# A change to a kernel

A Trainium2 kernel in raw Bass. Each change is traced through the code before it is run; then its result is given, and at the end why.

## The inputs

From the reference program:

~~~python
D_MODEL = 1024
BATCH = 1
SEQ = 256
DEPTH = 1
C_CONV = D_MODEL
K_CONV = 31
HEAD_DIM = 64
N_HEADS = D_MODEL // HEAD_DIM
N_KV_HEADS = N_HEADS // 8
GROUP = N_HEADS // N_KV_HEADS
WINDOW = 128
Q_BLOCK = 128
N_EXPERTS = 32
TOP_K = 4
D_FF = D_MODEL
SWIGLU_LIMIT = 7.0
SWIGLU_ALPHA = 1.702
MOE_BLOCK = 128
EPS = 1e-5
N_GLU = 2 * C_CONV
N_Q = N_HEADS * HEAD_DIM
N_KV = N_KV_HEADS * HEAD_DIM
N_GATE = 2 * D_MODEL
N_IN = N_GLU + N_Q + 2 * N_KV + N_GATE
kernel_name = "hybrid_conformer_swa_sink_alibi_moe"
_drawn_inputs = setup_inputs
def setup_inputs(seed: int = 0) -> dict:
    key = jax.random.key(seed)
    ks = jax.random.split(key, 26)
    f = jnp.float32
    nrm = lambda k, shape, s: jax.random.normal(k, shape, f) * s
    D, F, E = D_MODEL, D_FF, N_EXPERTS
    return {
        "x": nrm(ks[0], (BATCH, SEQ, D), 1.0),
        "g_mix": 1.0 + nrm(ks[1], (D,), 0.05),
        "w_in": nrm(ks[2], (D, N_IN), D ** -0.5),
        "b_in": nrm(ks[3], (N_IN,), 0.02),
        "conv_w": nrm(ks[4], (K_CONV, C_CONV), K_CONV ** -0.5),
        "conv_b": nrm(ks[5], (C_CONV,), 0.02),
        "conv_ln_g": 1.0 + nrm(ks[6], (C_CONV,), 0.05),
        "conv_ln_b": nrm(ks[7], (C_CONV,), 0.02),
        "w_conv_out": nrm(ks[8], (C_CONV, D), C_CONV ** -0.5),
        "b_conv_out": nrm(ks[9], (D,), 0.02),
        "attn_sinks": nrm(ks[10], (N_HEADS,), 0.5),
        "w_attn_out": nrm(ks[11], (N_Q, D), N_Q ** -0.5),
        "b_attn_out": nrm(ks[12], (D,), 0.02),
        "w_out": nrm(ks[13], (D, D), D ** -0.5),
        "g_ffn": 1.0 + nrm(ks[14], (D,), 0.05),
        "w_router": nrm(ks[15], (D, E), D ** -0.5),
        "b_router": nrm(ks[16], (E,), 0.01),
        "w_gate": nrm(ks[17], (E, D, F), D ** -0.5),
        "b_gate": nrm(ks[18], (E, F), 0.02),
        "w_up": nrm(ks[19], (E, D, F), D ** -0.5),
        "b_up": nrm(ks[20], (E, F), 0.02),
        "w_down": nrm(ks[21], (E, F, D), F ** -0.5),
        "b_down": nrm(ks[22], (E, D), 0.02),
        "g_final": 1.0 + nrm(ks[23], (D,), 0.05),
    }
def setup_inputs(seed=0):
    import zlib
    import numpy as np
    out = dict(_drawn_inputs(seed))
    spreads = {}
    factors = {'conv_ln_b': 3.074, 'b_gate': 6.501, 'b_up': 8.0, 'b_down': 6.139}
    for name, (base, spread) in spreads.items():
        noise = np.random.default_rng([zlib.crc32(name.encode()), seed]).standard_normal(out[name].shape)
        drawn = base * np.exp(spread * noise) if base else spread * noise
        out[name] = __import__('jax').numpy.asarray(drawn.astype(out[name].dtype))
    for name, factor in factors.items():
        out[name] = (out[name] * factor).astype(out[name].dtype)
    return out
~~~

## The kernel

This version passes the check below. Parts that the changes do not touch are left out, as marked.

~~~python
import concourse.bass as bass
from concourse import mybir
from contextlib import ExitStack
P = 128
D = 1024
T = 256
TT = T // P
C = D // P
KTAPS = 31
HD = 64
NH = 16
GROUP = 8
NE = 32
TOPK = 4
CAP = 64
# ... lines 16 to 21 left out
EXTRA = T * TOPK // CAP - 1
PASSES = T // CAP
# ... lines 24 to 26 left out
COLS = PIECE // C
KPP = PIECE // D
N_GLU, N_Q, N_KV = 2 * D, D, 2 * 2 * HD
GLU_COLS = [off + COLS * i for i in range(D // COLS) for off in (0, D)]
IN_COLS = GLU_COLS + [N_GLU + COLS * i for i in range((N_Q + N_KV + 2 * D) // COLS)]
NZ = len(IN_COLS)
N_GLUP = len(GLU_COLS)
N_QP = N_Q // COLS
KV_PIECE = N_GLUP + N_QP
GATE0 = KV_PIECE + 1
# ... lines 37 to 52 left out
VROWS = _row
def build(nc, t_in, out):
# ... lines 55 to 57 left out
    X = mybir.AxisListType.X
    ctx = ExitStack()
    with ctx:
        def sb(name, shape, dt=f32):
            return ctx.enter_context(nc.sbuf_tensor(name, shape, dt))
        def sem(name):
            return ctx.enter_context(nc.semaphore(name))
        ring = sb("ring", [P, SLOTS, PIECE])
        x = sb("x_tok", [P, TT, D])
        xh = sb("x_normed", [P, TT, D])
        hT = sb("hT", [P, C, T])
        u = sb("u_padded", [P, C, KTAPS - 1 + T])
# ... lines 70 to 88 stand in the diff
        before = sb("strictly_before", [P, P], bf16)
        ndist = sb("minus_distance", [P, 2 * P])
        iota = sb("slot_iota", [P, 2, CAP])
        sinks = sb("sinks", [P, NH])
        brt = sb("b_router", [P, NE])
        wrt = sb("w_router", [P, C, NE])
# ... lines 95 to 98 left out
        smax = sb("softmax_max", [P, 2, 4])
        sneg = sb("softmax_minus_max", [P, 2, 2, 4])
# ... lines 101 to 117 stand in the diff
        def over(t, off, *dims):
            flat = t[:].rearrange("p a b -> p (a b)") if len(t.shape) == 3 else t[:]
            n = 1
            for d in dims:
                n *= d
            ap = flat[:, off:off + n]
            if len(dims) == 2:
                ap = ap.rearrange("p (a b) -> p a b", a=dims[0])
            if len(dims) == 3:
                ap = ap.rearrange("p (a b c) -> p a b c", a=dims[0], b=dims[1])
            return ap
        cen = cv
        sq = over(u, 0, C, T)
        glu_work = sigb[:].rearrange("p a b c -> p (a b c)")
# ... lines 132 to 139 stand in the diff
        actT, xg, xT, yb = over(gates, 2048, 4, 2, CAP), over(gates, 2560, 512), over(gates, 3072, 4, 2, CAP), over(gates, 3584, 512)
        bdown = over(cv, 0, D)
        sel = over(cv, 1024, TT, CAP)
        selw = over(cv, 1152, TT, 2 * CAP)
        swT = over(cv, 1408, TT, P)
        bsel = over(cv, 1664, CAP)
        bgate, bup = rows_d[0:NE, :], rows_d[NE:2 * NE, :]
        gfin = glu_work
# ... lines 148 to 156 stand in the diff
        ROUTER_BANKS = ((0, 1), (2, 7))
        x_loaded, vecs_loaded, small_loaded, k_swapped = sem("x_loaded"), sem("vecs_loaded"), sem("small_loaded"), sem("k_swapped")
        bgu_loaded, bdown_loaded, gfin_loaded, out_stored = sem("bgu_loaded"), sem("bdown_loaded"), sem("gfin_loaded"), sem("out_stored")
        moe_full = [sem(f"moe_full{i}") for i in range(MSLOTS)]
        further_full = [sem(f"further_full{i}") for i in range(MPE)]
        slot_full = [sem(f"slot_full{i}") for i in range(SLOTS)]
        piece_done = sem("piece_done")
        consts = sem("consts")
        u_zero, u_ready = sem("u_zero"), sem("u_ready")
        squares, squares_dve, stds = sem("squares"), sem("squares_dve"), sem("stds")
        z_out, gates_on = sem("z_out"), sem("gates_on")
        ln_sq, ln_std, ln_sig = sem("ln_sq"), sem("ln_std"), sem("ln_sig")
        exps, pt_out, ot_out = sem("exps"), sem("pt_out"), sem("ot_out")
        vecsT, cwT, xTp = sem("vecsT"), sem("cwT"), sem("xTp")
        vtr, s_done, pt_done, pv_done, ln_mean, ln_var = (sem("vtr"), sem("s_done"), sem("pt_done"), sem("pv_done"),
                                                          sem("ln_mean"), sem("ln_var"))
        hfT_done, logit_done, rank_done = sem("hfT_done"), sem("logit_done"), sem("rank_done")
        dve = sem("dve_step")
        vecs_out, cw_out, xh_ready, hT_ready, v_out = sem("vecs_out"), sem("cw_out"), sem("xh_ready"), sem("hT_ready"), sem("v_out")
# ... lines 176 to 182 stand in the diff
        le_exp, rstd_ready = sem("le_exp"), sem("rstd_ready")
        n_ready, ov_ready, ov_step = sem("n_ready"), sem("ov_ready"), sem("ov_step")
        sel_ready, gathered, xg_out, xT_done, xT_ready = sem("sel_ready"), sem("gathered"), sem("xg_out"), sem("xT_done"), sem("xT_ready")
        selw_ready, swT_done, swT_out = sem("selw_ready"), sem("swT_done"), sem("swT_out")
        gmin_ready, sig_ready, act_steps, act_ready = sem("gmin_ready"), sem("sig_ready"), sem("act_steps"), sem("act_ready")
        actT_done, actT_out, yb_out = sem("actT_done"), sem("actT_out"), sem("yb_out")
        y_done, ysum_ready = sem("y_done"), sem("ysum_ready")
        def vec(name, c, rows=slice(0, P)):
            return vecs[rows, VEC[name][0] + c:VEC[name][0] + c + 1]
        def by_cols(n):
            return ring[:, n % SLOTS, :].rearrange("p (c n) -> p c n", c=C)
# ... lines 194 to 202 left out
        def blocks(eng, run):
            for r in range(CYCLE):
                run(r, r, 0)
            with eng.Fori(1, NE // CYCLE) as cycle:
                for r in range(CYCLE):
                    run(cycle * CYCLE + r, r, cycle)
            for r in range(NE % CYCLE):
                run(NE // CYCLE * CYCLE + r, r, NE // CYCLE)
        block = ctx.enter_context(nc.Block())
        @block.sync
        def _(sp):
            sp.dma_start(x[:], t_in["x"].rearrange("a (t p) d -> p (a t) d", p=P)).then_inc(x_loaded, 16)
            sp.wait_ge(vecs_loaded, 16 * (len(VEC) + 1))
            def fetch(n, dst, src):
                if n >= SLOTS:
                    sp.wait_ge(piece_done, n - SLOTS + 1)
                sp.dma_start(dst, src).then_inc(slot_full[n % SLOTS], 16)
# ... lines 220 to 250 left out
            def expert_pieces(b, r, cycle):
                for j in range(MPE):
                    if isinstance(b, int) and b * MPE + j < MSLOTS:
# ... lines 254 to 256 left out
            blocks(sp, expert_pieces)
            sp.wait_ge(n_ready, 1)
            n_blocks = sp.value_load(nblk_i[0:1, 0:1], min_val=NE, max_val=NBLK)
            with sp.If(NE < n_blocks):
                sp.wait_ge(ov_ready, 1)
                sp.wait_ge(piece_done, FRONT + NE * MPE)
                with sp.Fori(NE, NBLK) as b:
# ... lines 264 to 273 left out
        def _(pool):
            own = [0]
            def step(ins):
                own[0] += 1
                ins.then_inc(consts, 1)
                pool.wait_ge(consts, own[0])
            step(pool.memset(ident[:], 0.0))
            step(pool.affine_select(out=ident[:], in_=ident[:], compare_op=ALU.not_equal, fill=1.0, base=0,
                                    pattern=[[-1, P]], channel_multiplier=1))
# ... lines 283 to 288 stand in the diff
            step(pool.memset(ones[:], 1.0))
            step(pool.memset(ones_h[:], 1.0))
            step(pool.memset(before[:], 1.0))
            step(pool.affine_select(out=before[:], in_=before[:], compare_op=ALU.is_gt, fill=0.0, base=0,
# ... lines 293 to 299 left out
            step(pool.iota(iota[:], pattern=[[0, 2], [1, CAP]], base=0, channel_multiplier=0,
                           allow_small_or_imprecise_dtypes=True))
            for rows in (slice(0, NE), slice(NE, 2 * NE)):
                step(pool.iota(epart[rows, :], pattern=[[0, 1]], base=0, channel_multiplier=1,
# ... lines 304 to 307 left out
            for rows in (slice(0, NE), slice(NE, 2 * NE)):
                step(pool.affine_select(out=ehot[rows, 0:NE], in_=ehot[rows, 0:NE], compare_op=ALU.not_equal, fill=1.0,
                                        base=0, pattern=[[-1, NE]], channel_multiplier=1))
            pool.wait_ge(u_zero, 1)
            for i in range(N_GLUP // 2):
                pool.wait_ge(z_out, 2 * i + 2)
                pool.tensor_tensor(u[:, 2 * i:2 * i + 2, KTAPS - 1:], u[:, 2 * i:2 * i + 2, KTAPS - 1:],
                                   sigb[:, i % 2], ALU.mult).then_inc(u_ready, 1)
# ... lines 316 to 319 left out
        def _(act):
            for name, (row, n) in VEC.items():
                act.dma_start(vrows[row:row + n, :], t_in[name].rearrange("(c p) -> c p", p=P)).then_inc(vecs_loaded, 16)
# ... lines 323 to 331 left out
            def evacuate(n, dst, func=ACT.Identity):
                act.wait_ge(piece_done, n + 1)
                for j in range(2):
                    last = act.activation(dst[j], bank[n % 3][:, j * T:(j + 1) * T], func,
                                          bias=vec("b_in", IN_COLS[n] // P + j))
                return last.then_inc(z_out, 1)
            for i in range(N_GLUP // 2):
                evacuate(2 * i, [u[:, 2 * i + j, KTAPS - 1:] for j in range(2)])
# ... lines 340 to 342 left out
                for j in range(2):
                    last = act.activation(sigb[:, i % 2, j, :], bank[(2 * i + 1) % 3][:, j * T:(j + 1) * T], ACT.Sigmoid,
                                          bias=vec("b_in", IN_COLS[2 * i + 1] // P + j))
# ... lines 346 to 361 stand in the diff
                if q >= 1:
                    act.wait_ge(pv_done, q)
# ... lines 364 to 366 left out
            def attention_out(q):
                act.wait_ge(pv_done, q + 1)
                for n in range(TT):
                    last = act.activation(oT[:, 2 * q:2 * q + 2, n * P:(n + 1) * P],
                                          bank[6 + n][:, 0:T].rearrange("p (c s) -> p c s", c=2), ACT.Copy)
# ... lines 372 to 389 left out
            act.activation(ln_stds, bank[7][:, 0:T], ACT.Sqrt, scale=1.0 / D, bias=eps[:, 0:1]).then_inc(ln_std, 1)
# ... lines 391 to 416 left out
            act.activation(rt[:, 4], rt[:, 4], ACT.Exp).then_inc(le_exp, 1)
            act.dma_start(bdown[0:NE, :], t_in["b_down"]).then_inc(bdown_loaded, 16)
            act.dma_start(gfin, t_in["g_final"].partition_broadcast(P)).then_inc(gfin_loaded, 16)
# ... lines 420 to 429 stand in the diff
                act.activation(swT, B[:, 0:T].rearrange("p (t s) -> p t s", t=TT), ACT.Copy).then_inc(swT_out, 1)
# ... lines 431 to 445 stand in the diff
                act.activation(xh[:, t, :], x[:, t, :], ACT.Square, accum_out=ss[:, 2, t:t + 1]).then_inc(squares, 1)
                act.wait_ge(squares, 2 + TT + t)
# ... lines 448 to 450 left out
        def _(dv):
            own = [0]
            def step(ins):
                own[0] += 1
                ins.then_inc(dve, 1)
                dv.wait_ge(dve, own[0])
            dv.wait_ge(x_loaded, 16)
            dv.scalar_tensor_tensor(xh[:, 1, :], x[:, 1, :], 1.0, x[:, 1, :], ALU.mult, ALU.mult,
                                    accum_out=ss[:, 0, 1:2]).then_inc(squares_dve, 1)
            dv.wait_ge(vecsT, 1)
            dv.tensor_copy(vecs[:], bank[6][:, 0:VROWS]).then_inc(vecs_out, 1)
# ... lines 462 to 464 left out
            for t in range(TT):
                dv.tensor_scalar(xh[:, t, :], x[:, t, :], rstd[:, 0, t:t + 1], None, ALU.mult).then_inc(xh_ready, 1)
            g0 = VEC["g_mix"][0]
            for i in range(4):
                dv.wait_ge(xTp, i + 1)
                dv.tensor_tensor(hT[:, 2 * i:2 * i + 2, :], bank[i][:].rearrange("p (c t) -> p c t", c=2),
                                 vecs[:, g0 + 2 * i:g0 + 2 * i + 2].unsqueeze(2).to_broadcast([P, 2, T]),
# ... lines 472 to 478 stand in the diff
            with dv.Fori(0, C // 2) as i:
                dv.wait_ge(u_ready, i + 1)
                for k in range(KTAPS):
                    for j in range(2):
                        src = u[:, bass.ds(2 * i + j, 1), k:k + T].rearrange("p a t -> p (a t)")
                        dst = cv[:, bass.ds(2 * i + j, 1), :].rearrange("p a t -> p (a t)")
                        w = cw[:, bass.ds(2 * i + j, 1), k:k + 1].rearrange("p a t -> p (a t)")
                        if k == 0:
                            ins = dv.tensor_scalar(dst, src, w, vecs[:, bass.ds(cb + 2 * i + j, 1)], ALU.mult, ALU.add)
                        else:
                            dv.wait_ge(taps, 2 * KTAPS * i + 2 * k + j - 1)
                            ins = dv.scalar_tensor_tensor(dst, src, w, dst, ALU.mult, ALU.add)
                        ins.then_inc(taps, 1)
            dv.wait_ge(taps, C * KTAPS)
            def mask_and_max(q):
                heads = slice(4 * q, 4 * q + 4)
                dv.wait_ge(s_done, q + 1)
# ... lines 496 to 499 left out
                for j in range(4):
                    slope = SLOPES[4 * q + j] / SCALE
# ... lines 502 to 508 stand in the diff
                snk = sinks8[:, heads].unsqueeze(1).to_broadcast([P, 2, 4])
                step(dv.tensor_tensor(smax[:], smax[:], snk, ALU.max))
                step(dv.tensor_scalar(sneg[:, q % 2], smax[:], -SCALE, None, ALU.mult))
                snk = sinks[:, heads].unsqueeze(1).to_broadcast([P, 2, 4])
                dv.tensor_tensor(ssnk[:, q % 2], sneg[:, q % 2], snk, ALU.add).then_inc(s_masked, 1)
            def divide(q):
                dv.wait_ge(exps, q + 1)
                step(dv.tensor_tensor(ssum[:, q % 2], ssum[:, q % 2], ssnk[:, q % 2], ALU.add))
                step(dv.reciprocal(ssum[:, q % 2], ssum[:, q % 2]))
                for n, (lo, hi) in enumerate(((0, P), (P, 3 * P))):
                    last = dv.tensor_tensor(sc[:, q % 2, :, lo:hi], sc[:, q % 2, :, lo:hi],
                                            ssum[:, q % 2, n, :].unsqueeze(2).to_broadcast([P, 4, hi - lo]), ALU.mult)
                last.then_inc(p_ready, 1)
            def out_piece(k, i):
# ... lines 523 to 525 left out
                for j in range(2):
                    c = 2 * i + j
                    last = dv.scalar_tensor_tensor(gates[:, k * C + c, :], bank[n % 3][:, j * T:(j + 1) * T],
                                                   vec(("b_conv_out", "b_attn_out")[k], c), gates[:, k * C + c, :],
                                                   ALU.add, ALU.mult)
                last.then_inc(y_out, 1)
            def further_blocks():
                NP = PASSES - 1
                own = [0]
                def step(ins):
                    own[0] += 1
                    ins.then_inc(ov_step, 1)
                    dv.wait_ge(ov_step, own[0])
                dv.wait_ge(yb_out, NE)
                dv.memset(zero96, 0.0)
                for i in range(EXTRA):
                    dv.memset(blockno[:, i:i + 1], float(i + 1))
# ... lines 543 to 549 stand in the diff
                step(dv.tensor_tensor(tab, tab, ff.unsqueeze(1).to_broadcast([P, EXTRA, NP * NE]), ALU.mult))
                def picked(dst, values):
                    step(dv.tensor_tensor(tab2, tab, values.unsqueeze(1).to_broadcast([P, EXTRA, NP * NE]), ALU.mult))
                    step(dv.reduce_sum(dst, tab2, axis=X))
                relf = rel.rearrange("p a b -> p (a b)")
                for t in range(TT):
                    for k in range(NP):
                        last = dv.tensor_scalar(rel[:, k, :], rank[:, t, 0:NE], -float(CAP * (k + 1)), None, ALU.add)
                    step(last)
                    picked(rank[:, t, NE:NBLK], relf)
                    for k in range(NP):
                        last = dv.tensor_copy(rel[:, k, :], wts[:, t, 0:NE])
                    step(last)
                    picked(wts[:, t, NE:NBLK], relf)
                for k in range(NP):
                    last = dv.tensor_copy(rel[:, k, :], enum)
                step(last)
                picked(eids, relf)
                step(dv.tensor_scalar(ehot[:, NE:NBLK], eids[0:2 * NE, :], epart[:, 0:1], None, ALU.is_equal))
                dv.tensor_copy(eid_i[:], eids).then_inc(ov_ready, 1)
            dv.wait_ge(vtr, 1)
            dv.tensor_copy(v[:], bank[6][:, 0:T].rearrange("p (t c) -> p t c", t=TT)).then_inc(v_out, 1)
            mask_and_max(0)
            dv.reduce_sum(ln_sums, cv[:].rearrange("p c t -> p t c"), axis=X).then_inc(sums_ready, 1)
            dv.wait_ge(ln_mean, 1)
            step(dv.tensor_scalar(ln_means, bank[7][:, 0:T], 1.0 / D, None, ALU.mult))
            dv.tensor_tensor(cen[:], cv[:], ln_means.unsqueeze(1).to_broadcast([P, C, T]), ALU.subtract).then_inc(ln_cen, 1)
# ... lines 577 to 579 left out
            dv.reduce_sum(ln_sums, sq.rearrange("p c t -> p t c"), axis=X).then_inc(sums_ready, 1)
            dv.wait_ge(ln_std, 1)
            step(dv.reciprocal(ln_rstds, ln_stds))
            step(dv.tensor_tensor(cen[:], cen[:], ln_rstds.unsqueeze(1).to_broadcast([P, C, T]), ALU.mult))
            for c in range(C):
                last = dv.tensor_scalar(cen[:, c, :], cen[:, c, :], vec("conv_ln_g", c), vec("conv_ln_b", c), ALU.mult, ALU.add)
# ... lines 586 to 588 left out
            dv.tensor_tensor(cen[:], cen[:], sq, ALU.mult).then_inc(silu_ready, 1)
# ... lines 590 to 596 left out
            for i in range(NO):
                out_piece(1, i)
                dv.wait_ge(y_out, NO + i + 1)
                dv.tensor_tensor(gates[:, 2 * i:2 * i + 2, :], gates[:, 2 * i:2 * i + 2, :],
                                 gates[:, C + 2 * i:C + 2 * i + 2, :], ALU.add).then_inc(mixed_ready, 1)
            g1 = VEC["g_ffn"][0]
            for t in range(TT):
                if t == 0:
                    dv.wait_ge(residual_done, 1)
                else:
                    dv.wait_ge(piece_done, FRONT)
                for h in range(2):
                    last = dv.tensor_tensor(x[:, t, h * 512:(h + 1) * 512], x[:, t, h * 512:(h + 1) * 512],
                                            bank[3 + 2 * t + h][:], ALU.add)
                last.then_inc(xnew_ready, 1)
                for i in range(2):
                    dv.wait_ge(hfT_done, 2 * t + i + 1)
                    dv.tensor_tensor(hfT[:, 4 * i:4 * i + 4, t * P:(t + 1) * P],
                                     bank[ROUTER_BANKS[t][i]][:].rearrange("p (c s) -> p c s", c=4),
                                     vecs[:, g1 + 4 * i:g1 + 4 * i + 4].unsqueeze(2).to_broadcast([P, 4, P]),
                                     ALU.mult).then_inc(hfT_ready, 1)
            dv.wait_ge(stds, 2)
# ... lines 619 to 625 stand in the diff
                                               ALU.mult, ALU.add)
            step(last)
            dv.max(m8[:, 0, :], L[:, 0, :])
            step(dv.max(m8[:, 1, :], L[:, 1, :]))
            dv.tensor_tensor(le, L, m8[:, :, 0:1].to_broadcast([P, TT, NE]), ALU.subtract).then_inc(le_ready, 1)
            fourth = m8[:, :, TOPK - 1:TOPK].to_broadcast([P, TT, NE])
            dv.tensor_tensor(eq, L, fourth, ALU.is_equal)
            step(dv.tensor_tensor(gt, L, fourth, ALU.is_gt))
            for t in range(TT):
                step(dv.tensor_tensor_scan(cum[:, t, :], eq[:, t, :], eq[:, t, :], 0.0, ALU.add, ALU.max))
# ... lines 636 to 667 stand in the diff
                                            wts[:, t, bass.ds(b, 1)], ALU.is_equal, ALU.mult)
                last.then_inc(selw_ready, 1)
                dv.wait_ge(piece_done, b * MPE + (FRONT + NW))
                dv.tensor_scalar(gmin, A[:], LIMIT, None, ALU.min).then_inc(gmin_ready, 1)
                dv.wait_ge(sig_ready, b + 1)
                dv.tensor_tensor(gmin, gmin, sig, ALU.mult).then_inc(act_steps, 1)
                dv.wait_ge(piece_done, b * MPE + (FRONT + 2 * NW))
# ... lines 675 to 701 stand in the diff
                    last = dv.tensor_tensor(x[:, t, h * 512:(h + 1) * 512], x[:, t, h * 512:(h + 1) * 512], Y[t][h][:], ALU.add)
                last.then_inc(xnew_ready, 1)
            dv.wait_ge(gfin_loaded, 16)
            dv.wait_ge(xnew_ready, 2 * TT)
            for t in range(TT):
# ... lines 707 to 709 left out
                dv.scalar_tensor_tensor(ysum[:, t, :], x[:, t, :], rstd[:, 0, t:t + 1], gfin, ALU.mult, ALU.mult).then_inc(ysum_ready, 1)
        @block.tensor
# ... lines 712 to 718 stand in the diff
            last.then_inc(cwT, 1)
            def transpose_x(banks, done):
                for i in range(4):
                    for j in range(2):
                        for t in range(TT):
                            c = 2 * i + j
                            last = pe.transpose(bank[banks[i]][:, j * T + t * P:j * T + (t + 1) * P],
                                                xh[:, t, c * P:(c + 1) * P], ident[:])
# ... lines 727 to 730 left out
            def project(n, src):
# ... lines 732 to 739 left out
                for j in range(2):
                    for c in range(C):
# ... lines 742 to 767 stand in the diff
                    pe.wait_ge(ot_out, q)
                for k in range(3):
                    if k == 2:
                        pe.wait_ge(pt_out, 3 * q + 1)
                    for j in range(4):
                        last = pe.transpose(bank[6 + k % 2][:, j * P:(j + 1) * P],
                                            sc[:, q % 2, j, k * P:(k + 1) * P], ident[:])
                    last.then_inc(pt_done, 1)
            def attend(q):
                pe.wait_ge(pt_out, 3 * q + 3)
                kv = slice(q // 2 * HD, (q // 2 + 1) * HD)
                for dst, keys, k, start, stop in ((6, 0, 0, True, True), (7, 0, 1, True, False), (7, 1, 2, False, True)):
                    for par in range(2):
                        probs = pt[:, k, :].rearrange("p (c two s) -> p c two s", c=2, two=2)[:, :, par, :]
                        last = pe.matmul(bank[dst][par * HD:(par + 1) * HD, 0:T], v[:, keys, kv], probs,
                                         start=start, stop=stop)
                last.then_inc(pv_done, 1)
            def sum_over_partitions(done):
                pe.matmul(bank[7][:, 0:T], ones[:], ln_sums, start=True, stop=True).then_inc(done, 1)
# ... lines 787 to 790 left out
            for t in range(TT):
                last = pe.transpose(bank[6][:, t * P:(t + 1) * P], vT[:, t * P:(t + 1) * P], ident[:])
# ... lines 793 to 797 left out
            pe.wait_ge(cw_out, 1)
# ... lines 799 to 851 left out
            last.then_inc(residual_done, 1)
# ... lines 853 to 861 left out
            pe.wait_ge(member_ready, 1)
# ... lines 863 to 866 left out
            pe.matmul(bank[4][:, 2 * NE:3 * NE], ones_h[:], member_h[:, 1, :], start=False, stop=True).then_inc(rank_done, 1)
            def gather(k):
                pe.wait_ge(sel_ready, k + 1)
                for t in range(TT):
                    for h in range(2):
                        last = pe.matmul(G[h * CAP:(h + 1) * CAP, :], sel[:, t, :], xh[:, t, h * 512:(h + 1) * 512],
                                         start=(t == 0), stop=(t == TT - 1))
                last.then_inc(gathered, 1)
            def tokensT(k):
                pe.wait_ge(xg_out, k + 1)
                for i in range(4):
                    last = pe.transpose(G[:, i * P:(i + 1) * P], xg[:, i * P:(i + 1) * P], ident[:])
                last.then_inc(xT_done, 1)
            def scatter(ends=False):
                for t in range(TT):
                    for h in range(2):
                        rows = slice(h * CAP, (h + 1) * CAP)
                        last = pe.matmul(Y[t][h][:], swT[rows, t, :], yb[rows, :], start=False, stop=ends)
                    if ends:
                        last.then_inc(y_done, 1)
            def product(dst, first, piece, lhs, bias):
                if bias is not None:
                    rows = slice(0, NE) if bias is bgate else slice(NE, 2 * NE)
                    for h in range(2):
                        pe.matmul(dst[h * CAP:(h + 1) * CAP, :], bsel[rows, :], bias[:, h * 512:(h + 1) * 512],
                                  start=True, stop=False)
                for i in range(NW):
                    j = first + i
                    w = piece(j)
                    for k in range(KPP):
                        for h in range(2):
                            last = pe.matmul(dst[h * CAP:(h + 1) * CAP, :], lhs(KPP * i + k), w[:, k, h * 512:(h + 1) * 512],
# ... lines 899 to 906 left out
            def piece_of_cycle(r, cycle):
                def piece(j):
                    m = r * MPE + j
                    pe.wait_ge(moe_full[m % MSLOTS], cycle * (16 * CYCLE * MPE // MSLOTS) + 16 * (m // MSLOTS + 1))
                    return moe_slot(m)
                return piece
            def piece_of_further(i):
                def piece(j):
# ... lines 915 to 930 stand in the diff
                    pe.wait_ge(yb_out, b)
                    scatter()
                pe.wait_ge(act_ready, b + 1)
# ... lines 934 to 940 stand in the diff
                last.then_inc(swT_done, 1)
                pe.wait_ge(actT_out, b + 1)
                product(DN, 2 * NW, piece, lambda c: actT[:, c % 4, c // 4, :], None)
            pe.wait_ge(rtr_ready, 1)
            pe.wait_ge(xh_ready, 2 * TT)
            gather(0)
            for t in range(TT):
                last = pe.transpose(bank[5][0:NE, t * P:(t + 1) * P], wts[:, t, 0:NE], ident[:])
# ... lines 949 to 963 stand in the diff
_ORDER = ["x", "g_mix", "w_in", "b_in", "conv_w", "conv_b", "conv_ln_g", "conv_ln_b", "w_conv_out", "b_conv_out",
          "attn_sinks", "w_attn_out", "b_attn_out", "w_out", "g_ffn", "w_router", "b_router", "w_gate", "b_gate",
          "w_up", "b_up", "w_down", "b_down", "g_final"]
def kernel(**inputs):
# ... lines 968 to 976 left out
    out = nc.dram_tensor("out_y", (1, T, D), mybir.dt.float32, kind="ExternalOutput").ap()
# ... lines 978 to 980 left out
~~~

## The check

Each version is built for the chip and then run in the instruction-level simulator with its race detector on. The run must end, and the outputs must be finite and agree with the reference within bounds. A version can fail by a data race, a semaphore race, a deadlock, NaN or inf, wrong values, a read of memory that it has not written, or a refusal by the build. The simulator fills memory that was never written with NaN and refuses most reads of bytes that still belong to an earlier tile.

## Change 1, to the kernel above

~~~diff
--- before.py
+++ after.py
@@ -70,19 +70,19 @@
         cv = sb("conv_out", [P, C, T])
         gates = sb("gates", [P, 2 * C, T])
         qT = sb("qT", [P, C, T])
-        kdup = sb("kT_both_halves", [P, 2, T])
+        kpad = sb("kT_zero_padded", [P, 4, T])
         vT = sb("vT", [P, T])
         v = sb("v_tok", [P, TT, P])
         attn = sb("attention_work", [P, 9 * 4 * P])
         sc = attn[:, 0:6 * 4 * P].rearrange("p (b j s) -> p b j s", b=2, j=4)
         pt = attn[:, 6 * 4 * P:].rearrange("p (k s) -> p k s", k=3)
+        vrows = attn[0:VROWS, 0:P]
+        cw = attn[:, P:P + C * KTAPS].rearrange("p (c k) -> p c k", c=C)
         spare = sb("spare_piece", [P, PIECE])
         sigb = sb("glu_sigmoid", [P, 2, 2, T])
-        vrows = sb("vector_rows", [VROWS, P])
         vecs = sb("vectors", [P, VROWS])
         rows_d = sb("conv_w_rows_then_biases", [2 * NE, D])
         cwrows = rows_d[0:KTAPS, :]
-        cw = sb("conv_wT", [P, C, KTAPS])
         ident = sb("ident", [P, P])
         ones = sb("ones", [P, P])
         ones_h = sb("ones_bf16", [P, P], bf16)
@@ -101,17 +101,13 @@
         ssum = sb("softmax_sum", [P, 2, 2, 4])
         ssnk = sb("softmax_sink", [P, 2, 2, 4])
         sinks8 = sb("sinks_over_scale", [P, NH])
-        logits = sb("logits", [P, TT, NE])
         m8 = sb("top8", [P, TT, 8])
         quota = sb("router_small", [P, 4, TT])
         member_h = sb("member_bf16", [P, TT, NE], bf16)
-        member = sb("member", [P, TT, NE])
         wts = sb("weights", [P, TT, NBLK + 1])
         rank = sb("ranks", [P, TT, NBLK + 1])
         ehot = sb("expert_onehot", [2 * NE, NBLK + 1])
         epart = sb("expert_of_partition", [2 * NE, 1])
-        cnt = sb("expert_counts", [P, NE])
-        flag = sb("further_blocks", [P, PASSES - 1, NE])
         nblk_f = sb("n_blocks_f", [P, 2])
         nblk_i = sb("n_blocks", [P, 1], i32)
         eid_i = sb("expert_ids", [P, EXTRA], i32)
@@ -132,8 +128,10 @@
         ln_means, ln_stds, ln_rstds, ln_sums = (glu_work[:, k * T:(k + 1) * T] for k in range(4))
         oT = qT
         hfT = cv
-        rt = over(kdup, 0, 6 * TT, NE).rearrange("p (k t) e -> p k t e", k=6)
+        rt = over(kpad, 0, 6 * TT, NE).rearrange("p (k t) e -> p k t e", k=6)
         wT = vT[0:NE, :]
+        logits, member, cnt, flag = (over(kpad, 384, TT, NE), over(kpad, 448, TT, NE), over(kpad, 512, NE),
+                                     over(kpad, 544, PASSES - 1, NE))
         more = [spare[:], over(hT, 0, PIECE), over(u, 0, PIECE), attn[:, 0:PIECE], attn[:, PIECE:2 * PIECE],
                 over(qT, 0, PIECE)]
         gmin, sig, uclip, hidden = (over(gates, 512 * k, 512) for k in range(4))
@@ -148,9 +146,9 @@
         ysum = xh
         tab = over(gates, 0, EXTRA, (PASSES - 1) * NE)
         tab2 = over(gates, 1536, EXTRA, (PASSES - 1) * NE)
-        rel = over(kdup, 0, PASSES - 1, NE)
-        pos, blockno, eids, zero96, enum = (over(kdup, 96, 96), over(kdup, 192, EXTRA), over(kdup, 208, EXTRA),
-                                            over(kdup, 224, 96), over(kdup, 320, NE))
+        rel = over(kpad, 0, PASSES - 1, NE)
+        pos, blockno, eids, zero96, enum = (over(kpad, 96, 96), over(kpad, 192, EXTRA), over(kpad, 208, EXTRA),
+                                            over(kpad, 224, 96), over(kpad, 320, NE))
         bank = [ctx.enter_context(nc.psum_tensor(f"bank{i}", [P, 512], f32)) for i in range(8)]
         Y = [[bank[2 * t + h] for h in range(2)] for t in range(TT)]
         A, B, G, DN = bank[4], bank[5], bank[6], bank[7]
@@ -176,7 +174,7 @@
         taps = sem("taps")
         s_masked, p_ready = sem("s_masked"), sem("p_ready")
         ln_cen, ln_z, silu_ready, sums_ready = sem("ln_cen"), sem("ln_z"), sem("silu_ready"), sem("sums_ready")
-        residual_done, s_even = sem("residual_done"), sem("s_even")
+        residual_done, k_zeroed = sem("residual_done"), sem("k_zeroed")
         y_out, mixed_ready, xnew_ready = sem("y_out"), sem("mixed_ready"), sem("xnew_ready")
         hfT_ready, le_ready, member_ready, rtr_ready, wT_out = (sem("hfT_ready"), sem("le_ready"), sem("member_ready"),
                                                                 sem("rtr_ready"), sem("wT_out"))
@@ -283,6 +281,7 @@
             step(pool.memset(eps[:], EPS))
             assert own[0] == 3
             pool.memset(u[:, :, 0:KTAPS - 1], 0.0).then_inc(u_zero, 1)
+            pool.memset(kpad[:], 0.0).then_inc(k_zeroed, 1)
             pool.dma_start(sinks[:], t_in["attn_sinks"].partition_broadcast(P)).then_inc(small_loaded, 16)
             pool.dma_start(brt[:], t_in["b_router"].partition_broadcast(P)).then_inc(small_loaded, 16)
             pool.dma_start(wrt[:], t_in["w_router"].rearrange("(c p) e -> p c e", p=P)).then_inc(small_loaded, 16)
@@ -346,16 +345,17 @@
                 last.then_inc(z_out, 1)
             for i in range(N_QP):
                 evacuate(N_GLUP + i, [qT[:, 2 * i + j, :] for j in range(2)])
+            act.wait_ge(k_zeroed, 1)
             act.wait_ge(piece_done, KV_PIECE + 1)
             for g in range(2):
                 rows = slice(g * HD, (g + 1) * HD)
-                act.activation(kdup[rows, g, :], bank[KV_PIECE % 3][rows, 0:T], ACT.Identity,
+                act.activation(kpad[rows, 3 * g, :], bank[KV_PIECE % 3][rows, 0:T], ACT.Identity,
                                bias=vec("b_in", IN_COLS[KV_PIECE] // P, rows))
             act.activation(vT[:], bank[KV_PIECE % 3][:, T:2 * T], ACT.Identity,
                            bias=vec("b_in", IN_COLS[KV_PIECE] // P + 1)).then_inc(z_out, 1)
             act.wait_ge(z_out, KV_PIECE + 1)
             for g in range(2):
-                act.dma_start(kdup[(1 - g) * HD:(2 - g) * HD, g, :], kdup[g * HD:(g + 1) * HD, g, :]).then_inc(k_swapped, 16)
+                act.dma_start(kpad[(1 - g) * HD:(2 - g) * HD, g + 1, :], kpad[g * HD:(g + 1) * HD, 3 * g, :]).then_inc(k_swapped, 16)
             def gate_piece(i):
                 evacuate(GATE0 + i, [gates[:, 2 * i + j, :] for j in range(2)])
             def transposed_probs(q):
@@ -420,10 +420,11 @@
             def copy_xg(k):
                 act.wait_ge(gathered, k + 1)
                 act.activation(xg, G[:], ACT.Copy).then_inc(xg_out, 1)
-            def moe_block(b, off):
+            def moe_block(b, then_gather=True):
                 act.wait_ge(gmin_ready, b + 1)
                 act.activation(sig, gmin, ACT.Sigmoid, scale=ALPHA).then_inc(sig_ready, 1)
-                copy_xg(b + (off + 1))
+                if then_gather:
+                    copy_xg(b + 1)
                 act.wait_ge(actT_done, b + 1)
                 act.activation(actT, A[:].rearrange("p (k h s) -> p k h s", k=4, h=2), ACT.Copy).then_inc(actT_out, 1)
                 act.wait_ge(swT_done, b + 2)
@@ -431,15 +432,16 @@
                 act.wait_ge(piece_done, b * MPE + (FRONT + 3 * NW))
                 act.activation(yb, DN[:], ACT.Copy).then_inc(yb_out, 1)
             copy_xg(0)
-            with act.Fori(0, NE) as b:
-                moe_block(b, 0)
+            with act.Fori(0, NE - 1) as b:
+                moe_block(b)
+            moe_block(NE - 1, then_gather=False)
             act.wait_ge(n_ready, 1)
             n_blocks = act.value_load(nblk_i[0:1, 0:1], min_val=NE, max_val=NBLK)
             with act.If(NE < n_blocks):
-                copy_xg(NE + 1)
+                copy_xg(NE)
                 with act.Fori(NE, NBLK) as b:
                     with act.If(b < n_blocks):
-                        moe_block(b, 1)
+                        moe_block(b)
             act.preload_act_table(ACT.Sqrt)
             for t in range(TT):
                 act.wait_ge(xnew_ready, TT + t + 1)
@@ -472,7 +474,7 @@
                                  ALU.mult).then_inc(hT_ready, 1)
             cb = VEC["conv_b"][0]
             dv.wait_ge(cwT, 1)
-            dv.tensor_copy(cw[:], bank[7][:, 0:C * KTAPS].rearrange("p (c k) -> p c k", c=C)).then_inc(cw_out, 1)
+            dv.tensor_copy(cw, bank[7][:, 0:C * KTAPS].rearrange("p (c k) -> p c k", c=C)).then_inc(cw_out, 1)
             dv.wait_ge(small_loaded, 48)
             step(dv.tensor_scalar(sinks8[:], sinks[:], 1.0 / SCALE, None, ALU.mult))
             dv.wait_ge(cw_out, 1)
@@ -502,7 +504,7 @@
                     dv.scalar_tensor_tensor(sc[:, q % 2, j, 0:P], ndist[:, P:2 * P], slope,
                                             bank[3][:, j * P:(j + 1) * P], ALU.mult, ALU.add)
                     last = dv.scalar_tensor_tensor(sc[:, q % 2, j, P:3 * P], ndist[:], slope,
-                                                   bank[4 + j % 2][:, (j // 2) * T:(j // 2 + 1) * T], ALU.mult, ALU.add)
+                                                   bank[4 + j // 2][:, (j % 2) * T:(j % 2 + 1) * T], ALU.mult, ALU.add)
                 step(last)
                 dv.reduce_max(smax[:, 0, :], sc[:, q % 2, :, 0:P], axis=X)
                 step(dv.reduce_max(smax[:, 1, :], sc[:, q % 2, :, P:3 * P], axis=X))
@@ -543,7 +545,7 @@
                 for e in range(NE):
                     last = dv.memset(enum[:, e:e + 1], float(e))
                 step(last)
-                ff = flag[:].rearrange("p a b -> p (a b)")
+                ff = flag.rearrange("p a b -> p (a b)")
                 step(dv.tensor_tensor_scan(pos, ff, zero96, 0.0, ALU.add, ALU.add))
                 step(dv.tensor_tensor(tab, pos.unsqueeze(1).to_broadcast([P, EXTRA, NP * NE]),
                                       blockno.unsqueeze(2).to_broadcast([P, EXTRA, NP * NE]), ALU.is_equal))
@@ -619,7 +621,7 @@
             dv.reciprocal(rstd[:, 1, :], std[:, 1, :]).then_inc(rstd_ready, 1)
             dv.wait_ge(rstd_ready, 1)
             dv.tensor_scalar(xh[:, 1, :], x[:, 1, :], rstd[:, 1, 1:2], None, ALU.mult).then_inc(xh_ready, 1)
-            L, gt, eq, cum, le, tmp = logits[:], rt[:, 0], rt[:, 1], rt[:, 2], rt[:, 4], rt[:, 5]
+            L, gt, eq, cum, le, tmp = logits, rt[:, 0], rt[:, 1], rt[:, 2], rt[:, 4], rt[:, 5]
             dv.wait_ge(logit_done, TT)
             for t in range(TT):
                 last = dv.scalar_tensor_tensor(L[:, t, :], bank[3][:, t * NE:(t + 1) * NE], rstd[:, 1, t:t + 1], brt[:],
@@ -636,32 +638,33 @@
             step(dv.reduce_sum(quota[:, 0, :], gt, axis=X))
             step(dv.tensor_tensor(cum, cum, quota[:, 0, :].unsqueeze(2).to_broadcast([P, TT, NE]), ALU.add))
             step(dv.scalar_tensor_tensor(tmp, cum, float(TOPK), eq, ALU.is_le, ALU.mult))
-            step(dv.tensor_tensor(member[:], gt, tmp, ALU.add))
-            dv.tensor_copy(member_h[:], member[:]).then_inc(member_ready, 1)
+            step(dv.tensor_tensor(member, gt, tmp, ALU.add))
+            dv.tensor_copy(member_h[:], member).then_inc(member_ready, 1)
             dv.wait_ge(le_exp, 1)
-            step(dv.tensor_tensor(le, le, member[:], ALU.mult))
+            step(dv.tensor_tensor(le, le, member, ALU.mult))
             step(dv.reduce_sum(quota[:, 1, :], le, axis=X))
             step(dv.reciprocal(quota[:, 2, :], quota[:, 1, :]))
             dv.wait_ge(consts, 18)
             step(dv.tensor_tensor(wts[:, :, 0:NE], le, quota[:, 2, :].unsqueeze(2).to_broadcast([P, TT, NE]), ALU.mult))
             dv.wait_ge(rank_done, 1)
-            step(dv.scalar_tensor_tensor(tmp, bank[4][:, 0:TT * NE].rearrange("p (t e) -> p t e", t=TT), 1.0, member[:],
+            step(dv.scalar_tensor_tensor(tmp, bank[4][:, 0:TT * NE].rearrange("p (t e) -> p t e", t=TT), 1.0, member,
                                          ALU.add, ALU.mult))
             step(dv.tensor_scalar(rank[:, :, 0:NE], tmp, -1.0, None, ALU.add))
-            dv.tensor_copy(cnt[:], bank[4][:, TT * NE:(TT + 1) * NE]).then_inc(rtr_ready, 1)
-            def select(b, k):
-                if not isinstance(k, int) or k > 0:
-                    dv.wait_ge(gathered, k)
+            dv.tensor_copy(cnt, bank[4][:, TT * NE:(TT + 1) * NE]).then_inc(rtr_ready, 1)
+            def select(b):
+                if not isinstance(b, int) or b > 0:
+                    dv.wait_ge(gathered, b)
                 for t in range(TT):
                     last = dv.tensor_scalar(sel[:, t, :], iota[:, 0, :], rank[:, t, bass.ds(b, 1)], None, ALU.is_equal)
                 last.then_inc(sel_ready, 1)
-            def tokensT(b, k):
-                dv.wait_ge(xT_done, k + 1)
+            def tokensT(b):
+                dv.wait_ge(xT_done, b + 1)
                 dv.tensor_scalar(bsel[0:2 * NE, :], ones[0:2 * NE, 0:CAP], ehot[:, bass.ds(b, 1)], None, ALU.mult)
                 ge = vecs[:, g1:g1 + C].rearrange("p (h k) -> p k h", h=2).unsqueeze(3).to_broadcast([P, 4, 2, CAP])
                 dv.tensor_tensor(xT, G[:].rearrange("p (k h s) -> p k h s", k=4, h=2), ge, ALU.mult).then_inc(xT_ready, 1)
-            def moe_block(b, off):
-                select(b + 1, b + (off + 1))
+            def moe_block(b, then_gather=True):
+                if then_gather:
+                    select(b + 1)
                 dv.wait_ge(swT_done, b + 1)
                 for t in range(TT):
                     last = dv.tensor_scalar(selw[:, t, :], iota[:].rearrange("p a s -> p (a s)"), rank[:, t, bass.ds(b, 1)],
@@ -675,27 +678,29 @@
                 dv.tensor_scalar(uclip, B[:], LIMIT, -LIMIT, ALU.min, ALU.max).then_inc(act_steps, 1)
                 dv.wait_ge(act_steps, 2 * b + 2)
                 dv.scalar_tensor_tensor(hidden, uclip, 1.0, gmin, ALU.add, ALU.mult).then_inc(act_ready, 1)
-                tokensT(b + 1, b + (off + 1))
-            select(0, 0)
+                if then_gather:
+                    tokensT(b + 1)
+            select(0)
             dv.wait_ge(rtr_ready, 1)
             for k in range(1, PASSES):
-                last = dv.tensor_scalar(flag[:, k - 1, :], cnt[:], float(CAP * k), None, ALU.is_gt)
+                last = dv.tensor_scalar(flag[:, k - 1, :], cnt, float(CAP * k), None, ALU.is_gt)
             step(last)
-            step(dv.reduce_sum(nblk_f[:, 0:1], flag[:].rearrange("p a b -> p (a b)"), axis=X))
+            step(dv.reduce_sum(nblk_f[:, 0:1], flag.rearrange("p a b -> p (a b)"), axis=X))
             dv.tensor_scalar(nblk_i[:], nblk_f[:, 0:1], float(NE), None, ALU.add).then_inc(n_ready, 1)
-            tokensT(0, 0)
+            tokensT(0)
             dv.wait_ge(swT_done, 1)
             dv.tensor_copy(wT, bank[5][0:NE, 0:T]).then_inc(wT_out, 1)
-            with dv.Fori(0, NE) as b:
-                moe_block(b, 0)
+            with dv.Fori(0, NE - 1) as b:
+                moe_block(b)
+            moe_block(NE - 1, then_gather=False)
             n_blocks = dv.value_load(nblk_i[0:1, 0:1], min_val=NE, max_val=NBLK)
             with dv.If(NE < n_blocks):
                 further_blocks()
-                select(NE, NE + 1)
-                tokensT(NE, NE + 1)
+                select(NE)
+                tokensT(NE)
                 with dv.Fori(NE, NBLK) as b:
                     with dv.If(b < n_blocks):
-                        moe_block(b, 1)
+                        moe_block(b)
             for t in range(TT):
                 dv.wait_ge(y_done, t + 1)
                 for h in range(2):
@@ -712,7 +717,7 @@
         def _(pe):
             pe.wait_ge(consts, 2)
             pe.wait_ge(vecs_loaded, 16 * (len(VEC) + 1))
-            pe.transpose(bank[6][:, 0:VROWS], vrows[:], ident[0:VROWS, 0:VROWS]).then_inc(vecsT, 1)
+            pe.transpose(bank[6][:, 0:VROWS], vrows, ident[0:VROWS, 0:VROWS]).then_inc(vecsT, 1)
             for c in range(C):
                 last = pe.transpose(bank[7][:, c * KTAPS:(c + 1) * KTAPS], cwrows[:, c * P:(c + 1) * P],
                                     ident[0:KTAPS, 0:KTAPS])
@@ -742,26 +747,18 @@
                         last = pe.matmul(bank[n % 3][:, j * T:(j + 1) * T], w[:, c, j * P:(j + 1) * P], src[:, c, :],
                                          start=(c == 0), stop=(c == C - 1))
                 last.then_inc(piece_done, 1)
-            def head(q, j):
-                return slice(j % 2 * HD, (j % 2 + 1) * HD), 2 * q + j // 2
             def scores(q):
                 if q == 0:
                     pe.wait_ge(k_swapped, 32)
                 else:
                     pe.wait_ge(s_masked, q)
-                def first_tile(par):
-                    for j in (par, par + 2):
-                        rows, c = head(q, j)
-                        last = pe.matmul(bank[3][:, j * P:(j + 1) * P], qT[rows, c, 0:P], kdup[rows, q // 2, 0:P],
-                                         start=True, stop=True)
-                    return last
-                first_tile(0).then_inc(s_even, 1)
-                for j in (0, 2, 1, 3):
-                    rows, c = head(q, j)
-                    pe.matmul(bank[4 + j % 2][:, (j // 2) * T:(j // 2 + 1) * T], qT[rows, c, P:T],
-                              kdup[rows, q // 2, :], start=True, stop=True)
-                pe.wait_ge(s_even, q + 1)
-                first_tile(1).then_inc(s_done, 1)
+                for n in range(TT):
+                    keys = slice(0, (n + 1) * P)
+                    for j in range(2):
+                        dst = bank[3][:, j * T:(j + 1) * T] if n == 0 else bank[4 + j][:]
+                        last = pe.matmul(dst, qT[:, 2 * q + j, n * P:(n + 1) * P],
+                                         kpad[:, q // 2 * 2:q // 2 * 2 + 2, keys], start=True, stop=True)
+                last.then_inc(s_done, 1)
             def turn_probs(q):
                 pe.wait_ge(p_ready, q + 1)
                 if q >= 1:
@@ -915,16 +912,18 @@
                     pe.wait_ge(further_full[j], i * 16 + 16)
                     return moe_slot(j)
                 return piece
-            def moe_block(b, off, piece):
+            def moe_block(b, piece):
                 first = isinstance(b, int) and b == 0
-                pe.wait_ge(xT_ready, b + (off + 1))
+                then_gather = not (isinstance(b, int) and b == NE - 1)
+                pe.wait_ge(xT_ready, b + 1)
                 product(A, 0, piece, lambda c: xT[:, c % 4, c // 4, :], bgate)
                 if first:
                     pe.wait_ge(wT_out, 1)
                 else:
                     pe.wait_ge(swT_out, b)
                 product(B, NW, piece, lambda c: xT[:, c % 4, c // 4, :], bup)
-                gather(b + (off + 1))
+                if then_gather:
+                    gather(b + 1)
                 if first:
                     start_y()
                 else:
@@ -934,7 +933,8 @@
                 for i in range(4):
                     last = pe.transpose(A[:, i * P:(i + 1) * P], hidden[:, i * P:(i + 1) * P], ident[:])
                 last.then_inc(actT_done, 1)
-                tokensT(b + (off + 1))
+                if then_gather:
+                    tokensT(b + 1)
                 pe.wait_ge(selw_ready, b + 1)
                 for t in range(TT):
                     last = pe.transpose(B[:, t * P:(t + 1) * P], selw[:, t, :], ident[:])
@@ -949,15 +949,15 @@
             last.then_inc(swT_done, 1)
             tokensT(0)
             pe.wait_ge(bgu_loaded, 32)
-            blocks(pe, lambda b, r, cycle: moe_block(b, 0, piece_of_cycle(r, cycle)))
+            blocks(pe, lambda b, r, cycle: moe_block(b, piece_of_cycle(r, cycle)))
             pe.wait_ge(n_ready, 1)
             n_blocks = pe.value_load(nblk_i[0:1, 0:1], min_val=NE, max_val=NBLK)
             with pe.If(NE < n_blocks):
-                gather(NE + 1)
-                tokensT(NE + 1)
+                gather(NE)
+                tokensT(NE)
                 with pe.Fori(NE, NBLK) as b:
                     with pe.If(b < n_blocks):
-                        moe_block(b, 1, piece_of_further(b - NE))
+                        moe_block(b, piece_of_further(b - NE))
             pe.wait_ge(yb_out, n_blocks)
             pe.wait_ge(swT_out, n_blocks)
             scatter(True)
~~~

### Trace

1. The hunks in order.
   - Buffers: `kdup` [P,2,T] becomes `kpad` [P,4,T]. `vrows` and `cw` become views of `attn`. `logits`, `member`, `cnt` and `flag` become views of `kpad`. `rt`, `rel`, `pos` and others move to `kpad`.
   - Semaphores: `s_even` goes, `k_zeroed` comes. Pool adds a memset of `kpad`.
   - ACT: K goes to slots 0 and 3, and the swap DMAs fill slots 1 and 2.
   - ACT, DVE and PE `moe_block`: the `off` counter goes, and block 31 no longer prefetches.
   - DVE: the score reads use `bank[4 + j // 2]`, column `(j % 2) * T`.
   - PE: `scores` uses full 128-row contractions.

2. Space. `kpad` adds 2048 B per partition. Removed are `vrows` 512, `cw` 8*31*4 = 992, `logits` 256, `member` 256, `cnt` 128 and `flag` 3*32*4 = 384, together 2528 B. The total shrinks by 480 B.

3. `vrows` and `cw` in `attn`. `vrows` is columns 0..127 and `cw` is 128..375, so they are disjoint. Both lie inside `sc`, buffer 0 (0..1535). Does anything overwrite them too early? `vrows` is written by the ACT DMAs and read by PE behind `vecs_loaded`. DVE waits on `vecsT` before going on. `cw` is written after `cwT`, and DVE waits on `cw_out` before the taps. The first `sc` write is in `mask_and_max(0)`, after `dv.wait_ge(taps, C * KTAPS)` = 248, when every tap has completed. ACT and PE touch `sc` and `pt` only after `s_masked` or `p_ready`. The expert loads into `attn` have their waits in left-out lines; attention already used that region and lies later than the taps. No overlap in time appears.

4. Zero padding. Pool writes all of `kpad` and increments `k_zeroed`; it is not a `step`, so `consts` keeps its counts (18 is still awaited by DVE). ACT waits for `k_zeroed` ≥ 1, then writes rows 0..63 of slot 0 and rows 64..127 of slot 3. After `z_out` ≥ `KV_PIECE + 1` the DMAs run: g=0 takes rows 0..63 of slot 0 to rows 64..127 of slot 1; g=1 takes rows 64..127 of slot 3 to rows 0..63 of slot 2. PE waits for `k_swapped` 32, the full count of both, which chains back to ACT and Pool. Every byte PE reads is a K value or a written zero, so no NaN enters through the unused half.

5. Scores. `qT[:, 2q+j, ...]` holds heads 4q+2j (rows 0..63) and 4q+2j+1 (rows 64..127). The moving operand is slots 2*(q//2) and the next.
   - q=0: slots 0 and 1, K head 0 on the low rows, then on the high rows. q=3: slots 2 and 3, K head 1 likewise.
   - n=0: free size 2*128 = 256 into bank 3 at j*256. Head 2j+par lands at (2j+par)*128, which DVE reads as `j*P`.
   - n=1: free size 2*256 = 512 fp32, exactly one bank, in 4+j. Head j' lands in bank 4+j'//2 at (j'%2)*256, matching the changed DVE read.
   A 3-D moving operand with a 2-D output also occurs in `attend` with `probs`.

6. Does dropping `s_even` open a bank conflict? The old form mixed two row tiles in bank 3. Now every matmul spans all 128 rows, so there are no differing row tiles. Two `start=True` writes in bank 3 clear each other's written bits, but the Trainium skill's PSUM page says only the bits go, not data, and neither result is accumulated again. `s_done` rides on the last matmul; the TensorE page states that matmuls complete in program order. For q≥1 PE waits on `s_masked`, given after DVE has read banks 3 to 5.

7. Router views of `kpad`. `rt` is 0..383, `logits` 384..447, `member` 448..511, `cnt` 512..543, `flag` 544..639, all below 1024. The further-block scratch ends at 352, so `flag` survives until `ff` is read. First writes follow `logit_done`, long after PE's last score read, in PE order. Each view is written by DVE before its DVE reads: `logits` under `step(last)`, `member` under `step`, `cnt` through the wait on `rtr_ready`.

8. MoE counts, main blocks. Block 0: `select(0)` gives `sel_ready` 1, PE `gather(0)` gives `gathered` 1, `copy_xg(0)` gives `xg_out` 1, `tokensT(0)` gives `xT_done` 1, then `xT_ready` 1. DVE `moe_block(b)` runs `select(b+1)`, which waits for `gathered` b+1: the gather of b has finished with `sel`. At b=15 that is 16. At b=30 index 31 is prefetched. At b=31 ACT and DVE pass `then_gather=False`, leaving all of `sel_ready`, `gathered`, `xg_out`, `xT_done`, `xT_ready` at 32.

9. Does PE also skip at 31? `then_gather` on PE needs `b` to be an int. `blocks` gives int b only in the first cycle and in `for r in range(NE % CYCLE)`. If 32 were a multiple of `CYCLE`, block 31 would be a loop expression and PE would await `sel_ready` 33, which would hang. `CYCLE` is in a left-out line. What is printed: COLS = 256 gives PIECE = 2048, NW = 4, MPE = 12, and `more` has 6 slots. `16 * CYCLE * MPE // MSLOTS` has to be exact. If MSLOTS is SLOTS + 6 and SLOTS is 12, then 18 slots need CYCLE to be a multiple of 3, and with CYCLE = 3 the trailing loop is r = 0, 1 with int b = 30, 31. The presence of that trailing loop points to a nonzero remainder. The printed lines favour an int 31, but the constant itself stays unseen.

10. Waits that left with the skipped prefetch at 31. PE still waits on `swT_out` 31, `yb_out` 31, `act_ready` 32, `selw_ready` 32 and `actT_out` 32. ACT still waits for `actT_done` 32, `swT_done` 33, then the last `piece_done`. A, B and DN reuse is covered by those. G is untouched.

11. Further blocks. `further_blocks` waits for `yb_out` 32, which follows PE's last product. Its `tab2` (1536..2975) overlaps `hidden`, `actT` and part of `xg`; all their PE reads precede that. The next `xg` write, `copy_xg(32)`, needs `gathered` 33, which needs `select(32)`, issued after `further_blocks`. Then `select(32)` waits for `gathered` 32, PE `gather(32)` for `sel_ready` 33, `copy_xg(32)` for `gathered` 33, both `tokensT(32)` for 33, and block 32 for `xT_ready` 33. For b ≥ 32 all three engines always prefetch b+1, so the counts stay level. `bsel` and `xT` are rewritten only after `xT_done` 33, behind PE's last products.

12. Tail. DVE waits on `y_done`, and PE scatters after `yb_out` and `swT_out` reach n_blocks. ACT rewrites `xh` only after `xnew_ready` 3 and 4, behind every gather.

13. Weighing: no fault follows from the printed lines. The riskiest new access is the PE read of `kpad` across all rows, closed by `act.wait_ge(k_zeroed, 1)` followed by `pe.wait_ge(k_swapped, 32)`. The remaining doubt is the unseen `CYCLE`, which would turn into a hang if it divided 32. The forecast is a pass.

Verdict before the run: it passes the check (chance of passing: 84 in 100).

### Result

The version passed the check.

## Why change 1 passed

A near version was refused by the build:

~~~text
AssertionError: ran out of SBUF while allocating tensor weights (dt.float32[128, 2, 48]); need 384B, have 224B (base=229120, top=229344)
  line 978, in kernel: build(nc, aps, out)
  line 107, in build: wts = sb("weights", [P, TT, NBLK + 1])
  line 62, in sb: return ctx.enter_context(nc.sbuf_tensor(name, shape, dt))
~~~

From that version to this one:

~~~diff
--- before.py
+++ after.py
@@ -77,11 +77,11 @@
         sc = attn[:, 0:6 * 4 * P].rearrange("p (b j s) -> p b j s", b=2, j=4)
         pt = attn[:, 6 * 4 * P:].rearrange("p (k s) -> p k s", k=3)
+        vrows = attn[0:VROWS, 0:P]
+        cw = attn[:, P:P + C * KTAPS].rearrange("p (c k) -> p c k", c=C)
         spare = sb("spare_piece", [P, PIECE])
         sigb = sb("glu_sigmoid", [P, 2, 2, T])
-        vrows = sb("vector_rows", [VROWS, P])
         vecs = sb("vectors", [P, VROWS])
         rows_d = sb("conv_w_rows_then_biases", [2 * NE, D])
         cwrows = rows_d[0:KTAPS, :]
-        cw = sb("conv_wT", [P, C, KTAPS])
         ident = sb("ident", [P, P])
         ones = sb("ones", [P, P])
@@ -475,5 +475,5 @@
             cb = VEC["conv_b"][0]
             dv.wait_ge(cwT, 1)
-            dv.tensor_copy(cw[:], bank[7][:, 0:C * KTAPS].rearrange("p (c k) -> p c k", c=C)).then_inc(cw_out, 1)
+            dv.tensor_copy(cw, bank[7][:, 0:C * KTAPS].rearrange("p (c k) -> p c k", c=C)).then_inc(cw_out, 1)
             dv.wait_ge(small_loaded, 48)
             step(dv.tensor_scalar(sinks8[:], sinks[:], 1.0 / SCALE, None, ALU.mult))
@@ -718,5 +718,5 @@
             pe.wait_ge(consts, 2)
             pe.wait_ge(vecs_loaded, 16 * (len(VEC) + 1))
-            pe.transpose(bank[6][:, 0:VROWS], vrows[:], ident[0:VROWS, 0:VROWS]).then_inc(vecsT, 1)
+            pe.transpose(bank[6][:, 0:VROWS], vrows, ident[0:VROWS, 0:VROWS]).then_inc(vecsT, 1)
             for c in range(C):
                 last = pe.transpose(bank[7][:, c * KTAPS:(c + 1) * KTAPS], cwrows[:, c * P:(c + 1) * P],
~~~

SBUF space was the easiest thing to break. `kpad` is `[P, 4, T]` where `kdup` was `[P, 2, T]`, so each partition pays 2048 B more. Turning `logits`, `member`, `cnt` and `flag` into views returns 256 + 256 + 128 + 384 = 1024 B, which leaves +1024 B.

The near version stopped there: `weights` needed 384 B and 224 B were left, 160 B short. It differs only in `vrows` and `cw`, which had their own 512 B and 992 B. Here `vrows = attn[0:VROWS, 0:P]` and `cw = attn[:, P:P + C * KTAPS]` cost nothing. The 1504 B returned put the base before `weights` at 227616 instead of 229120, and the whole sum 480 B below the passing kernel.

The rule is the allocator's, from the message: top 229344. The SBUF page gives about 208 KiB usable after the DMA scratch; the message decides this build.

The sharing is safe by order. The views take columns 0..127 and 128..375 of `attn`. PE reads `vrows` before `vecsT`, on which DVE waits, and `dv.wait_ge(taps, C * KTAPS)` (248) ends every read of `cw` before the first score is written there.

On a chip. No chip run of this version is shown, and a pass in the simulator leaves that open.

The trace in hindsight. The forecast was right. Step 2 decided it: 2528 B removed against 2048 B added, starting from a kernel that fits. Step 3 then closed the price of that saving, the reuse of `attn` columns 0..375. 

Step 9 rested on the left-out `CYCLE` and on guessed values for SLOTS and MSLOTS; the pass settles its doubt, since an unmatched last prefetch would have hung in the simulator. Step 3 left the expert loads' waits to unseen lines; the pass shows no race there in this run. Step 2 named no limit, and needed none because the total falls.

To carry over. When a change enlarges one SBUF buffer and pays by turning others into views, add up the bytes of both sides, then check for each view that the earlier user of the shared bytes, view or host buffer, has completed its last access, read or write, before the later user first writes them.
